# A change to a kernel

A Trainium2 kernel in raw Bass. Each change is traced through the code before it is run; then its result is given, and at the end why.

## The inputs

From the reference program:

~~~python
D_MODEL = 1024
BATCH = 1
SEQ = 512
DEPTH = 2
DEC_BATCH = 8
DEC_SEQ = 8
PAST_LEN = 4096
PAGE_SIZE = 128
D_MIX = D_MODEL
D_LRU = D_MIX // 2
N_LRU_BLOCKS = 8
LRU_BLOCK = D_LRU // N_LRU_BLOCKS
CONV_W = 4
LRU_C = 8.0
D_GLA = D_MIX - D_LRU
GLA_HEADS = 4
GLA_DV = D_GLA // GLA_HEADS
GLA_DK = GLA_DV // 2
GLA_RANK = 16
GLA_NORMALIZER = 16.0
GLA_CHUNK = 64
D_FF = 2816
EPS = 1e-6
IN_WIDTHS = (D_LRU, D_LRU, GLA_HEADS * GLA_DK, GLA_HEADS * GLA_DK, D_GLA, D_GLA, GLA_RANK)
IN_SPLITS = tuple(int(s) for s in np.cumsum(IN_WIDTHS)[:-1])
D_IN = int(sum(IN_WIDTHS))
kernel_name = "hymba_rglru_gla_macaron_decode_step"
_drawn_inputs = setup_inputs
def setup_inputs(seed: int = 0) -> dict:
    key = jax.random.key(seed)
    ks = jax.random.split(key, 24)
    f32 = jnp.float32
    nrm = lambda k, shape, s: (jax.random.normal(k, shape, f32) * s)
    a0 = jax.random.uniform(ks[15], (DEPTH, D_LRU), f32, 0.9, 0.999)
    return {
        'x_prompt': nrm(ks[0], (BATCH, SEQ, D_MODEL), 1.0),
        'x_sample': nrm(ks[1], (DEC_BATCH, DEC_SEQ, D_MODEL), 1.0),
        'state_lru_h': nrm(ks[2], (DEPTH, DEC_BATCH, D_LRU), 0.5),
        'state_lru_conv': nrm(ks[3], (DEPTH, DEC_BATCH, CONV_W - 1, D_LRU), 1.0),
        'state_gla': nrm(ks[4], (DEPTH, DEC_BATCH, GLA_HEADS, GLA_DK, GLA_DV), 0.5),
        'norm_pre': 1.0 + nrm(ks[5], (DEPTH, 3, D_MODEL), 0.05),
        'norm_post': 1.0 + nrm(ks[6], (DEPTH, 3, D_MODEL), 0.05),
        'w_ffn_gate': nrm(ks[7], (DEPTH, 2, D_MODEL, D_FF), D_MODEL ** -0.5),
        'w_ffn_up': nrm(ks[8], (DEPTH, 2, D_MODEL, D_FF), D_MODEL ** -0.5),
        'w_ffn_down': nrm(ks[9], (DEPTH, 2, D_FF, D_MODEL), D_FF ** -0.5),
        'w_in': nrm(ks[10], (DEPTH, D_MODEL, D_IN), D_MODEL ** -0.5),
        'conv_w': nrm(ks[11], (DEPTH, CONV_W, D_LRU), CONV_W ** -0.5),
        'conv_b': nrm(ks[12], (DEPTH, D_LRU), 0.01),
        'lru_wa': nrm(ks[13], (DEPTH, N_LRU_BLOCKS, LRU_BLOCK, LRU_BLOCK), LRU_BLOCK ** -0.5),
        'lru_ba': nrm(ks[14], (DEPTH, D_LRU), 0.01),
        'lru_wx': nrm(ks[16], (DEPTH, N_LRU_BLOCKS, LRU_BLOCK, LRU_BLOCK), LRU_BLOCK ** -0.5),
        'lru_bx': nrm(ks[17], (DEPTH, D_LRU), 0.01),
        'lru_lambda': jnp.log(a0) - jnp.log1p(-a0),
        'lru_norm': 1.0 + nrm(ks[18], (DEPTH, D_LRU), 0.05),
        'gla_w_gate': nrm(ks[19], (DEPTH, GLA_RANK, GLA_HEADS * GLA_DK), GLA_RANK ** -0.5),
        'gla_b_gate': nrm(ks[20], (DEPTH, GLA_HEADS * GLA_DK), 0.01),
        'gla_norm': 1.0 + nrm(ks[21], (DEPTH, GLA_DV), 0.05),
        'w_out': nrm(ks[22], (DEPTH, D_MIX, D_MODEL), D_MIX ** -0.5),
    }
def setup_inputs(seed=0):
    import zlib
    import numpy as np
    out = dict(_drawn_inputs(seed))
    spreads = {}
    factors = {'lru_ba': 21.501, 'lru_bx': 8.0, 'gla_b_gate': 8.0}
    for name, (base, spread) in spreads.items():
        noise = np.random.default_rng([zlib.crc32(name.encode()), seed]).standard_normal(out[name].shape)
        drawn = base * np.exp(spread * noise) if base else spread * noise
        out[name] = __import__('jax').numpy.asarray(drawn.astype(out[name].dtype))
    for name, factor in factors.items():
        out[name] = (out[name] * factor).astype(out[name].dtype)
    return out
~~~

## The kernel

This version passes the check below. Parts that the changes do not touch are left out, as marked.

~~~python
import itertools
from contextlib import ExitStack
import concourse.bass as bass
from concourse import mybir
F32 = mybir.dt.float32
F32R = mybir.dt.float32r
U8 = mybir.dt.uint8
ALU = mybir.AluOpType
ACT = mybir.ActivationFunctionType
P = 128
D = 1024
DT = D // P
L = 2
SEQ = 512
NB, NS = 8, 8
G = 2
PT = SEQ // G
SG = NB // G
ST = SG * NS
T = PT + ST
# ... lines 21 to 23 left out
STARTS = (0, 8, 15)
LAST = len(CHUNKS) - 1
DL = 512
LT = DL // P
# ... lines 28 to 31 left out
HEADS = 4
DK, DV = 64, 128
PR = 2
RANK = 16
C = 128
LEVELS = [4, 8, 16, 32, 64]
EPS = 1e-6
TC = 96
NTC = T // TC
# ... lines 41 to 44 left out
PRE, POST, CONVW, CONVB, BA, BX, LAM, LNORM, GB, GNORM, NPAR = 0, 24, 48, 64, 68, 72, 76, 80, 84, 86, 87
# ... lines 46 to 56 left out
T_QUERIES = (6, 14, 18)
T_TRANSPOSES = (8, 16, 24)
# ... lines 59 to 65 stand in the diff
    def __init__(self, kind, l, g, f=0, c=0):
        self.kind, self.l, self.g, self.f, self.c = kind, l, g, f, c
        self.mixer = 2 * l + g
        self.first = 0
# ... lines 70 to 77 left out
    at = 0
    for s in order:
        s.first = at
# ... lines 81 to 84 left out
    return next(s.first for s in STAGES if (s.kind, s.l, s.g, s.f, s.c) == (kind, l, g, f, c))
# ... lines 86 to 99 left out
    name = SOURCES[u][0]
    return CHUNKS[int(name[3])] if name.startswith("w_d") else DT
# ... lines 102 to 109 stand in the diff
        while any(own == g for own, _ in self.live):
            mine = [(own, work) for own, work in self.live if own == g]
            over = [work for _, work in mine if next(work, "end") == "end"]
            self.live = [(own, work) for own, work in self.live if not any(work is o for o in over)]
class Steps:
    def __init__(self, eng, sem):
        self.eng, self.sem, self.made = eng, sem, 0
    def mark(self, ins):
        self.made += 1
        ins.then_inc(self.sem, 1)
        return self.made
    def after(self, made=None):
        self.eng.wait_ge(self.sem, self.made if made is None else made)
# ... lines 123 to 126 left out
def program(nc, a, ctx):
    cursor = [(nc.sbuf_base + 31) // 32 * 32]
    def sb(name, shape, dt=F32):
        size = 1 if dt == U8 else 4
        for n in shape[1:]:
            size *= n
        t = nc.alloc_sbuf_tensor_at(name, shape, dt, offset=cursor[0])
        cursor[0] += (size + 31) // 32 * 32
        assert cursor[0] <= nc.sbuf_usable_end, (name, cursor[0])
        return t
# ... lines 137 to 161 left out
    cols = sb("cols", [TC, 5 * NTC])
    inv = sb("inv", [TC, STATS * NTC])
    split = sb("split", [TC, 2, STATS * NTC], F32R)
    total = sb("total", [TC, NTC])
    epsv = [sb(f"epsv{g}", [TC, NTC]) for g in range(G)]
    minus_half = sb("minus_half", [TC, 5 * NTC])
    par = sb("par", [P, L * NPAR])
# ... lines 169 to 178 stand in the diff
    ident = sb("ident", [P, P])
    masks = sb("masks", [P, 6, C], U8)
    seqmask = sb("seqmask", [ST, SG])
# ... lines 182 to 188 left out
    wg2 = sb("wg2", [2 * RANK, L, PR * P])
    sc = sb("sc", [P, HEADS, C])
    scs = sb("scs", [ST, HEADS, ST])
    S = sb("S", [P, PR, DV])
    S0 = sb("S0", [P, SG, PR, DV])
    qkv = sb("qkv", [P, 2 * PR + HEADS, T])
    qk, vT = qkv[:, 0:2 * PR, :], qkv[:, 2 * PR:, :]
    bc = sb("bc", [P, PR, T])
    gT = sb("gT", [P, HEADS, T])
    oT = sb("oT", [P, HEADS, T])
# ... lines 199 to 202 left out
    dec, kf, vt, ket, kem = [], [], [], [], []
    for g in range(G):
        cursor[0] = operand_at[g]
        dec_at = cursor[0]
        dec.append(sb(f"dec{g}", [P, PR, NSL, C]))
        kf.append(sb(f"kf{g}", [P, PR, NSL - 1, C]))
        vt.append(sb(f"vt{g}", [P, HEADS * DV]))
        ket.append(sb(f"ket{g}", [P, PR * P]))
        assert cursor[0] <= operand_at[g] + 2 * DT * T * 4
# ... lines 212 to 218 stand in the diff
            t.append(sb(f"{k}{g}", [P, T]))
        gd.append(sb(f"gd{g}", [2 * RANK, T]))
        assert cursor[0] <= result_at[g] + DT * T * 4
        cursor[0] = result_at[g]
# ... lines 223 to 229 stand in the diff
    cursor[0] = hid_at
    gates = sb("gates", [P, LT, 2 * P])
# ... lines 232 to 237 stand in the diff
    def sem(name):
        return ctx.enter_context(nc.semaphore(name))
    x_landed = [[sem(f"x_landed{g}{k}") for k in range(4)] for g in range(G)]
    par_landed, const_landed, wgd_landed, gates_landed = (sem(k) for k in ("par_landed", "const_landed", "wgd_landed", "gates_landed"))
    raw_landed = [sem(f"raw_landed{s}") for s in range(RING)]
    hi_ready, lo_ready, unit_done, out_taken, out_taken_act = (
# ... lines 244 to 250 stand in the diff
    y_scaled, y_normed = [sem(f"y_scaled{g}") for g in range(G)], [sem(f"y_normed{g}") for g in range(G)]
    x_ready = [sem(f"x_ready{g}") for g in range(G)]
    x_by_dve = [sem(f"x_by_dve{g}") for g in range(G)]
    warm_ready = sem("warm_ready")
    hh_ready = [sem(f"hh_ready{g}") for g in range(G)]
    hl_ready = [sem(f"hl_ready{g}") for g in range(G)]
    dve_step, act_step, pool_step = sem("dve_step"), sem("act_step"), sem("pool_step")
    head_placed, tail_kept, ig_ready, h_kept = (sem(k) for k in ("head_placed", "tail_kept", "ig_ready", "h_kept"))
    xc_ready, ratio_ready, h_ready, lru_out = (sem(k) for k in ("xc_ready", "ratio_ready", "h_ready", "lru_out"))
    gates_done, i_ready, logs_ready, root_ready, gelu_ready = (
        sem(k) for k in ("gates_done", "i_ready", "logs_ready", "root_ready", "gelu_ready"))
    gd_done, gd_ready, logit_done, soft_ready, bc_ready = (sem(k) for k in ("gd_done", "gd_ready", "logit_done", "soft_ready", "bc_ready"))
    dec_e, dec_x, keys_ready, qf_ready, qe_ready = (sem(k) for k in ("dec_e", "dec_x", "keys_ready", "qf_ready", "qe_ready"))
    vt_done, ke_done, vt_kept, ke_kept = (sem(k) for k in ("vt_done", "ke_done", "vt_kept", "ke_kept"))
    narrow_done, wide_done, sc_ready, odd_done, o_done, o_kept, su_done, s_ready = (
        sem(k) for k in ("narrow_done", "wide_done", "sc_ready", "odd_done", "o_done", "o_kept", "su_done", "s_ready"))
    kem_ready, s_zero, s0_landed, s_stored, s0_stored = (sem(k) for k in ("kem_ready", "s_zero", "s0_landed", "s_stored", "s0_stored"))
    lru_squared, head_squared, g_ready, og_ready, val_ready = (
        sem(k) for k in ("lru_squared", "head_squared", "g_ready", "og_ready", "val_ready"))
# ... lines 270 to 301 left out
    def pair_at(slot, late=0):
# ... lines 303 to 319 left out
    def _(e):
        for u in range(RING):
# ... lines 322 to 324 left out
                    e.dma_start(x[0][:, 2 * k:2 * k + 2, :], a["xT"][:, 2 * k:2 * k + 2, 0, :]).then_inc(x_landed[0][k], 16)
# ... lines 326 to 332 stand in the diff
        e.dma_start(wgd[:, :, :], a["w_gd"]).then_inc(wgd_landed, 16)
        for s in STAGES:
            i = s.mixer
            n = {"ffn": 2 * CHUNKS[s.c] + DT, "win": 20, "wout": DT}[s.kind]
            for k in range(n):
                u = s.first + k
# ... lines 339 to 363 left out
    def _(e):
        sides = Sides()
        last_use = []
        kept = [0]
        event = [0]
        group_event = [0, 0]
        def unit(u, xh, xl, hidden=None, operands=None):
# ... lines 371 to 375 left out
            for kt in range(KT):
# ... lines 377 to 380 left out
                for part, (w, t) in enumerate([(w_h, xh), (w_h, xl), (w_l, xh)]):
# ... lines 382 to 390 stand in the diff
            if last_use:
                e.wait_ge(*last_use[-1])
        def token_sums(g, normed=None, final=False):
            sums_free()
            if final:
                e.wait_ge(sq_used[g], (DT - 1) * group_event[g] + DT - 2)
                columns(ssum[g], True, False)
                e.wait_ge(sq_ready[g], DT * (group_event[g] + 1))
                columns(sq[g][(DT - 1) % 2], False, True).then_inc(cols_ready, 1)
            else:
                e.wait_ge(sq_used[g], (DT - 1) * (group_event[g] + 1))
                columns(ssum[g], True, True).then_inc(cols_ready, 1)
# ... lines 403 to 416 left out
        def spread_quick():
            e.wait_ge(inv_ready, event[0])
            for t in range(NTC):
                mm = e.matmul(psS[:, 0, t * TC:(t + 1) * TC], inv[:, t:t + 1].broadcast_to([TC, P]), ident[0:TC, 0:TC],
# ... lines 421 to 471 left out
        def recurrence(s):
            i, g = s.mixer, s.g
            for slot in range(R_END):
                if slot == 1:
                    low_rank(s)
                t = slot // R_PERIOD
                if slot % R_PERIOD == 3 and t < LT:
                    q = LT * i + t
                    e.wait_ge(xc_ready, q + 1)
                    if q:
                        e.wait_ge(i_ready, q)
                    if t == 0:
                        e.wait_ge(gates_landed, 16 * (i + 1))
                        if i:
                            e.wait_ge(val_ready, 8 * i)
                    for gate_of in (0, 1):
                        mm = e.matmul(psM[:, gate_of, 0:T], gates[:, t, gate_of * P:(gate_of + 1) * P], xc[g][:, :], start=True, stop=True)
                    mm.then_inc(gates_done, 1)
                if slot == 4:
                    e.wait_ge(gd_ready, i + 1)
                    for pr in range(PR):
                        mm = e.matmul(psM[:, 2 + pr, 0:T], wg2[:, s.l, pr * P:(pr + 1) * P], gd[g][:, :], start=True, stop=True)
                    mm.then_inc(logit_done, 1)
                yield
        def scores(s, c):
# ... lines 497 to 499 left out
            K = kf[g]
# ... lines 501 to 505 left out
            for pr in range(PR):
                for v, m in enumerate(narrow):
                    for odd in (0, 1):
                        rows = slice(DK * odd, DK * odd + DK)
                        q = qf[rows, pr, 1 + v, 0:n].rearrange("p (b m) -> p b m", m=2 * m)[:, :, m:2 * m]
                        mm = e.matmul(psM[0:n, 2 + odd, pr * 256 + v * (n // 2):pr * 256 + (v + 1) * (n // 2)], K[rows, pr, v, 0:n], q,
                                      start=(pr == 0 and v == 0), stop=True, skip_group_check=True)
            mm.then_inc(narrow_done, 1)
            for pr in range(PR):
                for odd in (0, 1):
                    rows = slice(DK * odd, DK * odd + DK)
                    mm = e.matmul(psM[0:n, odd, pr * 256:pr * 256 + n], K[rows, pr, nl, 0:n], qf[rows, pr, 0, 0:n],
                                  start=(pr == 0), stop=True, skip_group_check=True)
                    if nl == 5:
                        mm = e.matmul(psM[:, odd, pr * 256 + n:pr * 256 + n + n // 2], K[rows, pr, 4, :], qf[rows, pr, 5, n // 2:n],
                                      start=False, stop=True, skip_group_check=True)
            mm.then_inc(wide_done, 1)
        def transposes(s, c):
            i, g = s.mixer, s.g
            cc = 3 * i + c
            t0, n, nl = chunk_shape(c)
# ... lines 527 to 533 left out
            for h in range(HEADS):
                mm = e.transpose(psM[0:n, 0, h * DV:(h + 1) * DV], vT[:, h, t0:t0 + n], ident[:, :])
            mm.then_inc(vt_done, 1)
            e.wait_ge(keys_ready, 2 * cc + 2)
            for pr in range(PR):
                mm = e.transpose(psM[0:n, 1, pr * P:(pr + 1) * P], kf[g][:, pr, nl + 1, 0:n], ident[:, :])
            mm.then_inc(ke_done, 1)
        def outputs(s, c):
            i, g = s.mixer, s.g
            cc = 3 * i + c
            t0, n, nl = chunk_shape(c)
            sample = c == 2
            e.wait_ge(sc_ready, cc + 1)
            e.wait_ge(vt_kept, cc + 1)
            e.wait_ge(qe_ready, cc + 1)
            if sample:
                e.wait_ge(s0_landed, 16 * (i + 1))
            elif cc:
# ... lines 552 to 572 stand in the diff
            i, g = s.mixer, s.g
            n = chunk_shape(c)[1]
            if c < 2:
                for h in range(HEADS):
                    rows = slice(DK * (h % 2), DK * (h % 2) + DK)
                    mm = e.matmul(psM[rows, 0, (h // 2) * DV:(h // 2 + 1) * DV], ket[g][0:n, h * DK:(h + 1) * DK],
                                  vt[g][0:n, h * DV:(h + 1) * DV], start=(h < 2), stop=True, skip_group_check=True)
            else:
                e.wait_ge(kem_ready, i + 1)
                for b in range(SG):
                    for h in range(HEADS):
                        rows = slice(DK * (h % 2), DK * (h % 2) + DK)
                        at = (b * PR + h // 2) * DV
                        mm = e.matmul(psM[rows, at // 512, at % 512:at % 512 + DV], kem[g][:, b, h * DK:(h + 1) * DK],
                                      vt[g][0:n, h * DV:(h + 1) * DV], start=(at % 512 == 0), stop=True, skip_group_check=True)
            mm.then_inc(su_done, 1)
        def attention(s):
            i, g = s.mixer, s.g
            for slot in range(T_VALUES + 2):
                for c, at in enumerate(T_TRANSPOSES):
                    if slot == at:
                        transposes(s, c)
                for c, at in enumerate(T_SCORES):
                    if slot == at:
                        scores(s, c)
# ... lines 598 to 626 stand in the diff
        warm = hidh[:, 0:2, :].rearrange("p a t -> p (a t)")
        stay_warm(WARM_UP)
# ... lines 629 to 631 left out
        for s in STAGES:
# ... lines 633 to 636 left out
            for k in range(n):
# ... lines 638 to 641 left out
                    need = (hl_ready[g], operand_round(s) - DT)
                unit(s.first + k, hh[g], hl[g], operands=need)
# ... lines 644 to 650 stand in the diff
            if s.kind == "ffn":
                for m in range(DT):
                    unit(s.first + n + m, hidh, hidl, hidden=hidden_before(s) if m == 0 else None)
# ... lines 654 to 661 left out
    def _(e):
        sides = Sides()
        steps = Steps(e, act_step)
        event = [0]
# ... lines 666 to 668 left out
        def hi(u):
            if u < UNITS:
                width = depth(u) * P
# ... lines 672 to 684 left out
        def keep_sums(width, bare=False):
            event[0] += 1
            e.wait_ge(cols_ready, event[0])
            if event[0] > 1:
                e.wait_ge(inv_ready, event[0] - 1)
            if floors[0]:
                e.wait_ge(floor_kept, floors[0])
            if bare:
                e.activation(cols[:, 0:width], psS[0:TC, 0, 288:288 + width], ACT.Copy).then_inc(cols_kept, 1)
            else:
                e.activation(cols[:, 0:width], psS[0:TC, 0, 288:288 + width], ACT.Identity, bias=epsc[0:TC, :]).then_inc(cols_kept, 1)
# ... lines 696 to 799 left out
        def factors(s, c):
            g = s.g
            cc = 3 * s.mixer + c
            t0, n, nl = chunk_shape(c)
# ... lines 804 to 813 left out
        def keep_transposes(s, c):
# ... lines 815 to 820 left out
            e.activation(vt[g][0:n, :], psM[0:n, 0, :], ACT.Copy).then_inc(vt_kept, 1)
            e.wait_ge(ke_done, cc + 1)
            e.activation(ket[g][0:n, :], psM[0:n, 1, 0:PR * P], ACT.Copy).then_inc(ke_kept, 1)
        def keep_outputs(s, c):
# ... lines 825 to 834 stand in the diff
                if slot == 0:
                    e.wait_ge(*taken(s.first + W_IN_ORDER.index(19)))
                    e.activation(gT[:, :, :], gT[:, :, :], ACT.Silu).then_inc(g_ready, 1)
                for c, at in enumerate(T_FACTORS):
# ... lines 839 to 843 left out
                for c, at in enumerate(T_OUTPUTS):
                    if slot == at + 1:
                        keep_outputs(s, c)
                if slot == T_SUMS - 1:
# ... lines 848 to 859 stand in the diff
                        e.wait_ge(su_done, 3 * i + 3)
                    e.activation(hh[g][:, k, :], val[g][k % VALS][:, :], ACT.Copy).then_inc(mix_hh, 1)
# ... lines 862 to 889 left out
        for s in STAGES:
# ... lines 891 to 893 left out
            if s.kind == "ffn":
                for j in range(CHUNKS[s.c]):
# ... lines 896 to 901 left out
                    e.activation(hidh[:, j, :], hid[:, :], ACT.Copy).then_inc(hidh_ready, 1)
                    hi(u + 1 + HI_AHEAD)
                    sides.step()
                for m in range(DT):
                    u = s.first + 2 * CHUNKS[s.c] + m
                    if s.c == 0:
                        e.wait_ge(unit_done, u + 1)
                        e.activation(y[g][:, m, :], bank(u), ACT.Copy).then_inc(out_taken_act, 1)
                    if s.c == LAST:
                        e.wait_ge(*taken(u))
                        scale_result(s, m, y[g][:, m, :]).then_inc(y_scaled[g], 1)
# ... lines 913 to 919 stand in the diff
                sides.start(g, attention(s))
            else:
                for m in range(DT):
                    u = s.first + m
# ... lines 924 to 935 left out
    def _(e):
        sides = Sides()
        steps = Steps(e, dve_step)
        event = [0]
# ... lines 940 to 943 left out
        def lo(u):
            if lows[0] == u < UNITS:
                lows[0] += 1
                width = depth(u) * P
# ... lines 948 to 950 left out
        def take(u, out, by, scale=None):
# ... lines 952 to 954 left out
            else:
                e.scalar_tensor_tensor(out, bank(u), scale, by, ALU.mult, ALU.mult).then_inc(out_taken, 1)
        def diagonal(by):
            k = len(spread_of)
            if k >= 2:
                e.wait_ge(spread_done, spread_of[k - 2])
            e.tensor_tensor(diag[k % 2][:, :, :, :], ident[0:TC, 0:TC].unsqueeze(1).unsqueeze(1).broadcast_to([TC, 2, NTC, TC]),
                            by.unsqueeze(3).broadcast_to([TC, 2, NTC, TC]), ALU.mult).then_inc(diag_ready, 1)
            spreads[0] += 1
            spread_of.append(spreads[0])
        def token_diagonal(quick=False):
            if quick:
                event[0] += 1
                spreads[0] += 1
                return
# ... lines 970 to 976 stand in the diff
        def rescale(g, m, n):
# ... lines 978 to 980 left out
            e.tensor_tensor(tiles, tiles, psS[:, 0, 0:T].unsqueeze(1).broadcast_to([P, n, T]), ALU.mult).then_inc(y_normed[g], 1)
        def add_pair(g, k):
            tiles = x[g][:, 2 * k:2 * k + 2, :]
            e.tensor_tensor(tiles, tiles, y[g][:, 2 * k:2 * k + 2, :], ALU.add).then_inc(x_by_dve[g], 1)
        def keep_rstd(out):
            e.wait_ge(spread_done, spreads[0])
            e.tensor_copy(out[:, :], psS[:, 0, 0:T]).then_inc(stat_free, 1)
# ... lines 988 to 1145 left out
        def state(s, c):
            g = s.g
            cc = 3 * s.mixer + c
            t0, n, nl = chunk_shape(c)
            e.wait_ge(su_done, cc + 1)
            for pr in range(PR):
                ins = e.scalar_tensor_tensor(S[:, pr, :], S[:, pr, :], eb[g][:, pr, t0 + n - 1:t0 + n], psM[:, 0, pr * DV:(pr + 1) * DV],
                                             ALU.mult, ALU.add)
            ins.then_inc(s_ready, 1)
        def attention(s):
            i, g = s.mixer, s.g
            for slot in range(T_VALUES + DT // 2):
# ... lines 1158 to 1174 left out
                if slot == T_TRANSPOSES[2] + 1:
                    e.wait_ge(ke_kept, 3 * i + 3)
                    e.wait_ge(qe_ready, 3 * i + 3)
                    e.tensor_tensor(kem[g][:, :, :], ket[g][0:ST, :].unsqueeze(1).broadcast_to([ST, SG, PR * P]),
                                    seqmask[:, :].unsqueeze(2).broadcast_to([ST, SG, PR * P]), ALU.mult).then_inc(kem_ready, 1)
                if slot == T_OUTPUTS[2] + 1:
                    e.wait_ge(o_done, 3 * i + 3)
                    last = eb[g][:, :, PT:T].rearrange("p r (b t) -> p b r t", t=NS)[:, :, :, NS - 1:NS]
                    scaled = steps.mark(e.tensor_tensor(S0[:, :, :, :], S0[:, :, :, :], last.broadcast_to([P, SG, PR, DV]), ALU.mult))
                if slot == T_OUTPUTS[2] + 2:
                    steps.after(scaled)
# ... lines 1186 to 1200 stand in the diff
                    if k >= VALS:
                        e.wait_ge(mix_hl, 8 * i + k - VALS + 1)
                    if k < LT:
                        if k == 0:
                            e.wait_ge(spread_done, before + 1)
                            e.wait_ge(lru_squared, i + 1)
                            e.wait_ge(cols_ready, event[0])
                        e.scalar_tensor_tensor(to[:, :], lruo[:, k, :], col(par, s.l * NPAR + LNORM + k), psS[:, 0, 0:T],
                                               ALU.mult, ALU.mult).then_inc(val_ready, 1)
                    else:
# ... lines 1211 to 1214 left out
                        e.scalar_tensor_tensor(to[:, :], gT[:, h, :], col(par, s.l * NPAR + GNORM), psM[:, h, 0:T],
                                               ALU.mult, ALU.mult).then_inc(val_ready, 1)
# ... lines 1217 to 1219 left out
        for m in range(DT):
            operand_lo(0, 0, 0, m)
# ... lines 1222 to 1228 stand in the diff
        e.wait_ge(setup_p, 1)
        def decay_rates():
            lam = par[:, :].rearrange("p (l k) -> p l k", l=L)[:, :, LAM:LAM + LT]
            t = [spt[:, k, :].rearrange("p (l k) -> p l k", l=L) for k in range(6)]
            made = 1
            def then(ins):
                nonlocal made
                made += 1
                ins.then_inc(setup_v, 1)
                e.wait_ge(setup_v, made)
            for slot in range(19):
                if slot == 13:
                    for l in range(L):
                        for st, f in enumerate((0.5, 1.0, 0.5)):
                            at = l * NPAR + POST + st * DT
                            ins = e.tensor_scalar(ph[:, l * 24 + st * DT:l * 24 + (st + 1) * DT], par[:, at:at + DT], f, None, ALU.mult)
# ... lines 1245 to 1260 left out
                if slot == 18:
                    e.wait_ge(wgdh_ready, 1)
                    for l in range(L):
                        ins = e.tensor_tensor(wgp[:, l, :, RANK:], wgd[:, l, :].rearrange("p (k r) -> p k r", r=RANK),
# ... lines 1265 to 1269 left out
        for s in STAGES:
# ... lines 1271 to 1273 left out
            if s.kind == "ffn":
# ... lines 1275 to 1286 left out
                for m in range(DT):
                    u = s.first + 2 * CHUNKS[s.c] + m
                    if s.c:
                        e.wait_ge(unit_done, u + 1)
                        if s.c == 1 and m == 0:
                            e.wait_ge(*taken(first_unit("ffn", s.l, g, s.f, 0) + 2 * CHUNKS[0] + DT - 1))
                        e.tensor_tensor(y[g][:, m, :], bank(u), y[g][:, m, :], ALU.add).then_inc(out_taken, 1)
# ... lines 1294 to 1300 stand in the diff
                    if n < LT:
# ... lines 1302 to 1307 left out
                        e.tensor_tensor(xlp[:, XP:XA].rearrange("p (b t) -> p b t", t=XS)[:, :, CW - 1:XS],
                                        psD[:, u % BANKS, PT:T].rearrange("p (b t) -> p b t", t=NS),
                                        rstd[g][:, PT:T].rearrange("p (b t) -> p b t", t=NS), ALU.mult).then_inc(out_taken, 1)
# ... lines 1311 to 1330 left out
    def _(e):
        sides = Sides()
        steps = Steps(e, pool_step)
        event = [0]
# ... lines 1335 to 1343 left out
        def root(width, floor=None, keep=None, quick=False):
            event[0] += 1
            e.wait_ge(cols_kept, event[0])
            if last_read:
                e.wait_ge(*last_read[-1])
            of = cols
            if floor is not None:
                of = total
                e.wait_ge(floor_kept, kept[0])
                steps.mark(e.tensor_tensor(total[:, :], cols[:, 0:NTC], epsv[floor][:, :], ALU.add))
                steps.after()
            power = e.tensor_tensor(inv[:, 0:width], of[:, 0:width], minus_half[:, 0:width], ALU.pow)
            if quick:
                power.then_inc(inv_ready, 1)
                spreads[0] += 1
                last_read.append((spread_done, spreads[0]))
            else:
                steps.mark(power)
                steps.after()
                steps.mark(e.tensor_copy(split[:, 0, 0:width], inv[:, 0:width]))
                steps.after()
                e.tensor_tensor(split[:, 1, 0:width], inv[:, 0:width], split[:, 0, 0:width].bitcast(F32), ALU.subtract).then_inc(inv_ready, 1)
                made = width // NTC
                spreads[0] += made
                diags[0] += made
                last_read.append((diag_ready, diags[0]))
            if keep is not None:
                e.tensor_scalar(epsv[keep][:, :], cols[:, 0:NTC], EPS, None, ALU.mult).then_inc(floor_kept, 1)
                kept[0] += 1
# ... lines 1373 to 1421 left out
        def recurrence(s):
            i, l, g = s.mixer, s.l, s.g
            for slot in range(R_END + 6):
                if slot == 0:
                    if g == 0:
                        if l:
                            e.wait_ge(s_stored, 16 * l)
                        e.memset(S[:, :, :], 0.0).then_inc(s_zero, 1)
                t = slot // R_PERIOD
                if slot % R_PERIOD == 1 and t < LT:
                    out = state_out[:, l * LT + t, :]
                    e.wait_ge(*taken(s.first + R_PERIOD * t))
                    e.tensor_copy(tail[:, t, :] if g == 0 else out[:, O_CP:O_CS], xlp[:, PT:XP])
                    e.tensor_copy(out[:, O_CS:O_HP].rearrange("p (b t) -> p b t", t=CW - 1)[:, SG * g:SG * g + SG, :], xls[:, :, NS:XS])\
                        .then_inc(tail_kept, 1)
                if slot % R_PERIOD == 2 and t < LT - 1:
                    e.wait_ge(tail_kept, LT * i + t + 1)
                    head(s, t + 1)
                t = (slot - 5) // R_PERIOD
                if slot >= 5 and (slot - 5) % R_PERIOD == 0 and t < LT:
                    e.wait_ge(i_ready, LT * i + t + 1)
                    e.tensor_tensor(ig[g][:, :], ig[g][:, :], xc[g][:, :], ALU.mult).then_inc(ig_ready, 1)
                t = (slot - 8) // R_PERIOD
                if slot >= 8 and (slot - 8) % R_PERIOD == 0 and t < LT:
                    out = state_out[:, l * LT + t, :]
                    e.wait_ge(h_ready, LT * i + t + 1)
                    e.tensor_copy(hlast[:, t:t + 1] if g == 0 else out[:, O_HP:O_HS], oT[:, t, PT - 1:PT])
                    e.tensor_copy(out[:, O_HS + SG * g:O_HS + SG * g + SG], oT[:, t, PT:T].rearrange("p (b t) -> p b t", t=NS)[:, :, NS - 1])\
                        .then_inc(h_kept, 1)
                yield
# ... lines 1452 to 1483 left out
        def queries(s, c, pr):
            g = s.g
            cc = 3 * s.mixer + c
            t0, n, nl = chunk_shape(c)
# ... lines 1488 to 1490 left out
            e.tensor_tensor(qf[:, pr, 0:nl + 1, 0:n], dec[g][:, pr, 0:nl + 1, 0:n],
                            qk[:, pr, t0:t0 + n].unsqueeze(1).broadcast_to([P, nl + 1, n]), ALU.mult).then_inc(qf_ready, 1)
        def queries_state(s, c):
            g = s.g
            cc = 3 * s.mixer + c
            t0, n, nl = chunk_shape(c)
# ... lines 1497 to 1503 stand in the diff
                for c, at in enumerate(T_EXPONENTS):
                    if at <= slot < at + (4 if c < 2 else 1):
                        exponents(s, c, slot - at)
                for c, at in enumerate(T_QUERIES):
# ... lines 1508 to 1512 left out
                    if slot == at + 1 and c < 2:
# ... lines 1514 to 1522 stand in the diff
                if slot == T_SUMS + 2:
                    e.tensor_tensor(gT[:, 2:4, :], gT[:, 2:4, :], oT[:, 2:4, :], ALU.mult).then_inc(og_ready, 1)
                for k in pair_at(slot, 1):
                    e.wait_ge(mix_hh, 8 * i + k + 1)
                    e.tensor_tensor(hl[g][:, k, :], val[g][k % VALS][:, :], hh[g][:, k, :].bitcast(F32), ALU.subtract).then_inc(mix_hl, 1)
# ... lines 1528 to 1538 stand in the diff
        e.memset(tinyc[:, :], TINY)
        e.memset(minus_half[:, :], -0.5)
        e.memset(sc[:, :, :], 0.0)
        e.memset(scs[:, :, :], 0.0).then_inc(setup_p, 1)
# ... lines 1543 to 1546 left out
        for s in STAGES:
# ... lines 1548 to 1550 left out
            if s.kind == "ffn":
# ... lines 1552 to 1557 left out
                for m in range(DT):
                    if s.c == LAST and not (last_stage(s) and m == DT - 1):
                        add_square(g, m)
# ... lines 1561 to 1567 stand in the diff
            else:
                for m in range(DT):
# ... lines 1570 to 1575 left out
def layouts(x_prompt, x_sample, state_lru_h, state_lru_conv, state_gla, norm_pre, norm_post, w_ffn_gate, w_ffn_up,
# ... lines 1577 to 1599 left out
    masks = np.zeros((P, 6, C), f)
# ... lines 1601 to 1607 left out
    out = {
        "xT": np.stack(xg).reshape(G, T, DT, P).transpose(3, 2, 0, 1),
        "w_gu": gu.reshape(-1, P, D),
        "w_in": wi[:, W_IN_ORDER].reshape(-1, P, D),
        "w_gd": w_in[:, :, 20 * P:].reshape(L, DT, P, RANK).transpose(2, 0, 1, 3).reshape(P, L, DT * RANK),
        "w_g2": np.concatenate([gla_w_gate.transpose(1, 0, 2)] * 2),
        "w_ax": gates.reshape(L, P, LT, 2 * P),
        "w_out": units(w_out).reshape(-1, P, D),
        "par": par.reshape(P, L * NPAR),
# ... lines 1617 to 1623 stand in the diff
        rows = slice(STARTS[c] * P, (STARTS[c] + n) * P)
        out[f"w_d{c}"] = units(w_ffn_down[:, :, rows, :]).reshape(-1, P, n * P)
    return out
OUTPUTS = {"yT": (P, DT, G, T), "states": (P, L * LT, NST), "gla_p": (L, P, PR, DV), "gla_s": (L, P, NB, PR, DV)}
def kernel(**inputs):
    import numpy as np
# ... lines 1630 to 1645 left out
~~~

## The check

Each version is built for the chip and then run in the instruction-level simulator with its race detector on. The run must end, and the outputs must be finite and agree with the reference within bounds. A version can fail by a data race, a semaphore race, a deadlock, NaN or inf, wrong values, a read of memory that it has not written, or a refusal by the build. The simulator fills memory that was never written with NaN and refuses most reads of bytes that still belong to an earlier tile.

## Change 1, to the kernel above

~~~diff
--- before.py
+++ after.py
@@ -59,7 +59,8 @@
 T_SCORES = (10, 18, 26)
 T_OUTPUTS = (13, 21, 28)
 T_SUMS = 31
-T_VALUES = T_SUMS + 5
+T_LRU_SUM = 15
+T_VALUES = T_SUMS + 4
 STATS = 1 + HEADS
 VALS = 4
 class Stage:
@@ -102,8 +103,8 @@
 class Sides:
     def __init__(self):
         self.live = []
-    def start(self, g, work):
-        self.live.append((g, work))
+    def start(self, g, work, first=False):
+        self.live.insert(0 if first else len(self.live), (g, work))
     def step(self):
         self.live = [(g, work) for g, work in self.live if next(work, "end") != "end"]
     def finish(self, g):
@@ -169,10 +170,9 @@
     ph = sb("ph", [P, L * 24])
     sp8 = sb("sp8", [P, L * LT])
     nsp8 = sb("nsp8", [P, L * LT])
-    spt = sb("spt", [P, 6, L * LT])
     ones = sb("ones", [P, P], F32R)
-    means = sb("means", [P, 1])
-    pick = sb("pick", [P, STATS, STATS])
+    means = sb("means", [P, 3])
+    half = sb("half", [P, 2])
     qkvs = sb("qkvs", [P, 2 * PR + HEADS])
     epsc = sb("epsc", [P, 1])
     tinyc = sb("tinyc", [P, 1])
@@ -212,7 +212,7 @@
         cursor[0] = dec_at
         kem.append(sb(f"kem{g}", [ST, SG, PR * P]))
     xc, rg, ig, tau, aa, l1, l2 = ([], [], [], [], [], [], [])
-    squares, val, eb, qe, gd, rows = [], [], [], [], [], []
+    squares, val, eb, qe, qpad, gd = [], [], [], [], [], []
     for g in range(G):
         cursor[0] = result_at[g]
         for t, k in zip((xc, rg, ig, tau, aa, l1, l2), ("xc", "rg", "ig", "tau", "aa", "l1", "l2")):
@@ -223,7 +223,7 @@
         squares.append(sb(f"squares{g}", [P, 4, T]))
         eb.append(sb(f"eb{g}", [P, PR, T]))
         qe.append(sb(f"qe{g}", [P, PR, C]))
-        rows.append(sb(f"rows{g}", [STATS, T]))
+        qpad.append(sb(f"qpad{g}", [P, PR, SG, 2, NS]))
         assert cursor[0] <= result_at[g] + DT * T * 4
         cursor[0] = result_at[g]
         val.append([sb(f"val{g}{s}", [P, T]) for s in range(VALS)])
@@ -232,6 +232,7 @@
     cursor[0] = result_at[1]
     maskf = sb("maskf", [P, 6, C])
     wgd = sb("wgd", [P, L, DT * RANK])
+    spt = sb("spt", [P, 6, L * LT])
     psD = ctx.enter_context(nc.psum_tensor("psD", [P, BANKS, 512], F32))
     psS = ctx.enter_context(nc.psum_tensor("psS", [P, 1, 512], F32))
     psM = ctx.enter_context(nc.psum_tensor("psM", [P, 4, 512], F32))
@@ -244,7 +245,7 @@
         sem(k) for k in ("hi_ready", "lo_ready", "unit_done", "out_taken", "out_taken_act"))
     silu_ready, hidh_ready, hidl_ready = (sem(k) for k in ("silu_ready", "hidh_ready", "hidl_ready"))
     setup_v, setup_a, setup_p, wgdh_ready, wgdl_ready = (sem(k) for k in ("setup_v", "setup_a", "setup_p", "wgdh_ready", "wgdl_ready"))
-    rows_ready, rows_kept = sem("rows_ready"), sem("rows_kept")
+    lru_summed = sem("lru_summed")
     sq_ready, sq_used = [sem(f"sq_ready{g}") for g in range(G)], [sem(f"sq_used{g}") for g in range(G)]
     cols_ready, cols_kept, inv_ready, diag_ready, spread_done, stat_free = (
         sem(k) for k in ("cols_ready", "cols_kept", "inv_ready", "diag_ready", "spread_done", "stat_free"))
@@ -326,7 +327,7 @@
             if u == 1:
                 e.dma_start(ident[:, :], a["ident"]).then_inc(ident_landed, 16)
         for t, src in ((maskf, "masks"), (seqmask, "seqmask"), (cont, "cont"), (sth, "st_h"), (stc, "st_conv"),
-                       (wg2, "w_g2")):
+                       (wg2, "w_g2"), (half, "half")):
             e.dma_start(t[:], a[src]).then_inc(const_landed, 16)
         for k in range(4):
             e.dma_start(x[1][:, 2 * k:2 * k + 2, :], a["xT"][:, 2 * k:2 * k + 2, 1, :]).then_inc(x_landed[1][k], 16)
@@ -382,9 +383,9 @@
                     mm = e.matmul(out, w[:, kt * P:(kt + 1) * P], t[:, kt, :],
                                   start=(kt == 0 and part == 0), stop=(kt == KT - 1 and part == 2))
             mm.then_inc(unit_done, 1)
-        def columns(src, first, stop):
+        def columns(src, first, stop, k=0, at=0):
             for t in range(NTC):
-                mm = e.matmul(psS[0:TC, 0, 288 + t:289 + t], src[:, t * TC:(t + 1) * TC], means[:, :],
+                mm = e.matmul(psS[0:TC, 0, 288 + at + t:289 + at + t], src[:, t * TC:(t + 1) * TC], means[:, k:k + 1],
                               start=(first and t == 0), stop=stop, skip_group_check=True)
             return mm
         def sums_free():
@@ -552,21 +553,25 @@
                 e.wait_ge(s_ready, cc)
             if c == 0 and g == 0:
                 e.wait_ge(s_zero, s.l + 1)
-            for odd in (1, 0):
+            if sample:
+                for h in range(HEADS):
+                    e.matmul(psM[:, 2, h * ST:(h + 1) * ST], vt[g][0:n, h * DV:(h + 1) * DV], scs[0:n, 2 * (h % 2) + h // 2, 0:n],
+                             start=(h == 0), stop=False, skip_group_check=True)
+                heads = psM[:, 2, 0:HEADS * ST].rearrange("p (r o b t) -> p r o b t", r=PR, o=2, b=SG)
                 for pr in range(PR):
-                    h = 2 * pr + odd
-                    mm = e.matmul(psM[:, 2 + odd, pr * C:pr * C + n], vt[g][0:n, h * DV:(h + 1) * DV],
-                                  (scs if sample else sc)[0:n, 2 * odd + pr, 0:n], start=(pr == 0), stop=False, skip_group_check=True)
-                if odd and sample:
-                    mm.then_inc(odd_done, 1)
-            if sample:
-                e.wait_ge(odd_done, i + 1)
-            for pr in range(PR):
-                for b in range(SG if sample else 1):
+                    for b in range(SG):
+                        mm = e.matmul(heads[:, pr, :, b, :], S0[:, b, pr, :], qpad[g][:, pr, b, :, :],
+                                      start=False, stop=True, skip_group_check=True)
+            else:
+                for odd in (1, 0):
+                    for pr in range(PR):
+                        h = 2 * pr + odd
+                        e.matmul(psM[:, 2 + odd, pr * C:pr * C + n], vt[g][0:n, h * DV:(h + 1) * DV], sc[0:n, 2 * odd + pr, 0:n],
+                                 start=(pr == 0), stop=False, skip_group_check=True)
+                for pr in range(PR):
                     for odd in (0, 1):
                         rows = slice(DK * odd, DK * odd + DK)
-                        state, at, width = (S0[rows, b, pr, :], b * NS, NS) if sample else (S[rows, pr, :], 0, n)
-                        mm = e.matmul(psM[:, 2 + odd, pr * C + at:pr * C + at + width], state, qe[g][rows, pr, at:at + width],
+                        mm = e.matmul(psM[:, 2 + odd, pr * C:pr * C + n], S[rows, pr, :], qe[g][rows, pr, 0:n],
                                       start=False, stop=True, skip_group_check=True)
             mm.then_inc(o_done, 1)
         def states(s, c):
@@ -598,29 +603,23 @@
                 for c, at in enumerate(T_OUTPUTS):
                     if slot == at:
                         outputs(s, c)
+                    if slot == at + (c == 2):
                         states(s, c)
                 if slot == T_SUMS:
                     sums_free()
-                    e.wait_ge(lru_squared, i + 1)
-                    for t in range(LT):
-                        e.matmul(psS[0:STATS, 0, 0:T], pick[:, 0, :], squares[g][:, t, :], start=(t == 0), stop=False)
+                    e.wait_ge(lru_summed, i + 1)
+                    columns(squares[g][:, 0, :], True, True, 1)
                     e.wait_ge(head_squared, i + 1)
                     for h in range(HEADS):
-                        mm = e.matmul(psS[0:STATS, 0, 0:T], pick[:, 1 + h, :], vT[:, h, :], start=False, stop=(h == HEADS - 1))
-                    mm.then_inc(rows_ready, 1)
-                if slot == T_SUMS + 1:
-                    e.wait_ge(rows_kept, i + 1)
-                    for t in range(NTC):
-                        mm = e.transpose(psS[0:TC, 0, 288 + t * STATS:288 + (t + 1) * STATS], rows[g][:, t * TC:(t + 1) * TC],
-                                         ident[0:STATS, 0:STATS])
+                        mm = columns(vT[:, h, :], False, True, 2, (1 + h) * NTC)
                     mm.then_inc(cols_ready, 1)
                     event[0] += 1
                     last_use.append((val_ready, 8 * i + LT))
-                if slot == T_SUMS + 4:
+                if slot == T_SUMS + 3:
                     spread_one()
                     e.wait_ge(s_ready, 3 * i + 3)
                 for h in range(HEADS):
-                    if slot == T_SUMS + 4 + (h + 1) // 2:
+                    if slot == T_SUMS + 3 + (h + 1) // 2:
                         spread(psM[:, h, 0:T])
                 yield
         e.wait_ge(warm_ready, 1)
@@ -644,7 +643,7 @@
                 if s is STAGES[0] and k == 2:
                     sides.start(1, first_norm(1))
                 if s.kind == "win" and k == 0:
-                    sides.start(g, recurrence(s))
+                    sides.start(g, recurrence(s), True)
                 sides.step()
                 if k == 2 and s.kind == "ffn" and s.c == 0:
                     sides.finish(g)
@@ -825,10 +824,13 @@
             cc = 3 * s.mixer + c
             t0, n, nl = chunk_shape(c)
             e.wait_ge(o_done, cc + 1)
-            for odd in (0, 1):
-                ins = e.activation(oT[:, :, :].rearrange("p (r o) t -> p r o t", o=2)[:, :, odd, t0:t0 + n],
-                                   psM[:, 2 + odd, 0:PR * C].rearrange("p (r t) -> p r t", r=PR)[:, :, 0:n], ACT.Copy)
-            ins.then_inc(o_kept, 1)
+            if c == 2:
+                e.activation(oT[:, :, t0:t0 + n], psM[:, 2, 0:HEADS * ST].rearrange("p (h t) -> p h t", h=HEADS), ACT.Copy).then_inc(o_kept, 1)
+            else:
+                for odd in (0, 1):
+                    ins = e.activation(oT[:, :, :].rearrange("p (r o) t -> p r o t", o=2)[:, :, odd, t0:t0 + n],
+                                       psM[:, 2 + odd, 0:PR * C].rearrange("p (r t) -> p r t", r=PR)[:, :, 0:n], ACT.Copy)
+                ins.then_inc(o_kept, 1)
         def attention(s):
             i, g = s.mixer, s.g
             for slot in range(T_VALUES + DT // 2):
@@ -848,12 +850,7 @@
                     e.wait_ge(o_kept, 3 * i + 3)
                     e.activation(vT[:, :, :], oT[:, :, :], ACT.Square).then_inc(head_squared, 1)
                 if slot == T_SUMS:
-                    e.wait_ge(rows_ready, i + 1)
-                    if i:
-                        e.wait_ge(cols_kept, event[0])
-                    e.activation(rows[g][:, :], psS[0:STATS, 0, 0:T], ACT.Identity, bias=epsc[0:STATS, :]).then_inc(rows_kept, 1)
-                if slot == T_SUMS + 1:
-                    keep_sums(STATS * NTC, True)
+                    keep_sums(STATS * NTC)
                 for k in pair_at(slot):
                     e.wait_ge(val_ready, 8 * i + k + 1)
                     if k == 0:
@@ -913,7 +910,7 @@
                     hi(u + HI_AHEAD)
                     sides.step()
             elif s.kind == "win":
-                sides.start(g, recurrence(s))
+                sides.start(g, recurrence(s), True)
                 for k in range(20):
                     hi(s.first + k + HI_AHEAD)
                     sides.step()
@@ -970,7 +967,7 @@
             inverse_ready()
             diagonal(split[:, :, 0:NTC].bitcast(F32))
         def stat_diagonal(k):
-            diagonal(split[:, :, :].bitcast(F32).rearrange("p s (t k) -> p s t k", k=STATS)[:, :, :, k])
+            diagonal(split[:, :, k * NTC:(k + 1) * NTC].bitcast(F32))
         def inverse_ready():
             event[0] += 1
             e.wait_ge(inv_ready, event[0])
@@ -1186,15 +1183,15 @@
                     e.wait_ge(su_done, 3 * i + 3)
                     s0 = S0[:, :, :, :].rearrange("p b r v -> p (b r v)")
                     e.tensor_tensor(s0, s0, psM[:, 0:2, :].rearrange("p o n -> p (o n)"), ALU.add).then_inc(s_ready, 1)
-                if slot == T_SUMS + 3:
+                if slot == T_SUMS + 2:
                     inverse_ready()
                     before = spreads[0]
                     stat_diagonal(0)
                     stat_diagonal(1)
-                if slot == T_SUMS + 4:
+                if slot == T_SUMS + 3:
                     stat_diagonal(2)
                     stat_diagonal(3)
-                if slot == T_SUMS + 5:
+                if slot == T_SUMS + 4:
                     stat_diagonal(4)
                 for k in pair_at(slot):
                     to = val[g][k % VALS]
@@ -1222,7 +1219,7 @@
         lo(1)
         lo(2)
         lo(3)
-        e.wait_ge(const_landed, 16 * 6)
+        e.wait_ge(const_landed, 16 * 7)
         e.wait_ge(ident_landed, 16)
         token_diagonal(True)
         keep_rstd(rstd[0])
@@ -1294,7 +1291,7 @@
                     lo(u + LO_AHEAD)
                     sides.step()
             elif s.kind == "win":
-                sides.start(g, recurrence(s))
+                sides.start(g, recurrence(s), True)
                 for k in range(20):
                     u = s.first + k
                     n = W_IN_ORDER[k]
@@ -1497,7 +1494,14 @@
             if cc:
                 e.wait_ge(o_done, cc)
             e.wait_ge(dec_x, cc + 1)
-            e.tensor_tensor(qe[g][:, :, 0:n], qk[:, 0:PR, t0:t0 + n], eb[g][:, :, t0:t0 + n], ALU.mult).then_inc(qe_ready, 1)
+            if c == 2:
+                for odd in (0, 1):
+                    ins = e.scalar_tensor_tensor(qpad[g][:, :, :, odd, :], qk[:, 0:PR, t0:t0 + n].rearrange("p r (b t) -> p r b t", t=NS),
+                                                 half[:, odd:odd + 1], eb[g][:, :, t0:t0 + n].rearrange("p r (b t) -> p r b t", t=NS),
+                                                 ALU.mult, ALU.mult)
+            else:
+                ins = e.tensor_tensor(qe[g][:, :, 0:n], qk[:, 0:PR, t0:t0 + n], eb[g][:, :, t0:t0 + n], ALU.mult)
+            ins.then_inc(qe_ready, 1)
         def attention(s):
             i, g = s.mixer, s.g
             for slot in range(T_VALUES + DT // 2 + 1):
@@ -1514,9 +1518,14 @@
                         queries(s, c, 1)
                     if slot == at + 2 and c < 2:
                         queries_state(s, c)
+                if slot == T_LRU_SUM:
+                    e.wait_ge(lru_squared, i + 1)
+                    steps.mark(e.tensor_tensor(squares[g][:, 0:2, :], squares[g][:, 0:2, :], squares[g][:, 2:4, :], ALU.add))
+                    steps.after()
+                    e.tensor_tensor(squares[g][:, 0, :], squares[g][:, 0, :], squares[g][:, 1, :], ALU.add).then_inc(lru_summed, 1)
+                if slot == T_SUMS:
+                    root(STATS * NTC)
                 if slot == T_SUMS + 1:
-                    root(STATS * NTC)
-                if slot == T_SUMS:
                     e.wait_ge(g_ready, i + 1)
                     e.wait_ge(o_kept, 3 * i + 3)
                     e.tensor_tensor(gT[:, 0:2, :], gT[:, 0:2, :], oT[:, 0:2, :], ALU.mult)
@@ -1528,11 +1537,8 @@
                 yield
         e.memset(hidh[:, 0:2, :].bitcast(F32), 1.0).then_inc(warm_ready, 1)
         e.memset(ones[:, :].bitcast(F32), 1.0)
-        e.memset(means[:, :], 1.0 / D)
-        for k in range(STATS):
-            e.memset(pick[:, k, k:k + 1], 1.0 / (DV if k else DL))
-            if k < STATS - 1:
-                e.memset(pick[:, k:k + 2, :].rearrange("p a b -> p (a b)")[:, k + 1:k + 1 + STATS], 0.0)
+        for k, width in enumerate((D, DL, DV)):
+            e.memset(means[:, k:k + 1], 1.0 / width)
         e.memset(qkvs[:, 0:PR], DK ** -0.5)
         e.memset(qkvs[:, PR:], 1.0)
         e.memset(epsc[:, :], EPS)
@@ -1561,7 +1567,7 @@
                     sides.step()
             elif s.kind == "win":
                 head(s, 0)
-                sides.start(g, recurrence(s))
+                sides.start(g, recurrence(s), True)
                 for k in range(20):
                     sides.step()
                 sides.start(g, attention(s))
@@ -1617,7 +1623,7 @@
         "st_h": state_lru_h.reshape(L, NB, LT, P).transpose(3, 0, 2, 1).reshape(P, L * LT, NB),
         "st_conv": state_lru_conv.reshape(L, NB, CW - 1, LT, P).transpose(4, 0, 3, 1, 2).reshape(P, L * LT, NB, CW - 1),
         "st_gla": state_gla.reshape(L, NB, PR, P, DV).transpose(0, 3, 1, 2, 4),
-        "ident": np.eye(P, dtype=f), "masks": masks,
+        "ident": np.eye(P, dtype=f), "masks": masks, "half": np.repeat(np.eye(2, dtype=f), DK, axis=0),
         "seqmask": np.repeat(np.eye(SG, dtype=f), NS, axis=0), "cont": cont,
     }
     for c, n in enumerate(CHUNKS):
~~~

### Trace

1. Hunks in order.
   - Constants: T_VALUES goes from 36 to 35; T_LRU_SUM=15 is new.
   - `Sides.start` can insert first; all four engines' `recurrence(s)` calls pass True.
   - `spt` moves to `result_at[1]`, `pick` and `rows` go, `means` becomes [P,3], and `half` and `qpad` are new.
   - `rows_ready`/`rows_kept` go; `lru_summed` is new.
   - The `half` load makes seven constant loads.
   - `columns` takes k and at.
   - Sample `outputs` uses psM bank 2 alone, drops `odd_done`, and `states(2)` moves one slot later.
   - The statistics go straight to psS 288.., one slot earlier.
   - `keep_outputs`, `keep_sums`, `stat_diagonal` and DVE slots follow; the const wait becomes 16*7.
   - Pool gets padded queries, the squares sum at slot 15 and `root` at T_SUMS.
   - `means` memsets and the `half` array are new.

2. Space in the result region, 8*288*4 = 9216 bytes. squares 0..4608, eb ..6912, qe ..7936, qpad 2*4*2*8*4 = 512 bytes to 8448. The assert holds. The permanent area shrinks by `spt` and `pick`.

3. What did qpad's bytes hold? xc..l2 occupy 0..8064 in steps of 1152 and gd 8064..9216, so qpad covers the last 128 bytes of l2 and 384 of gd. qe already takes l2's first 1024 bytes from chunk 0. gd is read by the matmuls ending in `logit_done`, from which bc, the decays and `dec_x` descend; `queries_state` waits on `dec_x`. The next writer of y[g] comes after the mixer's outputs. The printed lines give an order.

4. spt lies after maskf (3072) and wgd (1024), at 4096..4288 of y[1]'s region. Can it be overwritten before `decay_rates` ends? wgd, in the same region, is read at slot 18, the last of its 19 slots. spt's uses are inside that same routine. Its lifetime is bounded by wgd's.

5. `half`: np.repeat(eye(2),64,axis=0) is [128,2], matching the tile. Seven DMAs give 112, and DVE waits 16*7. Pool reads it only after `dec_x`, deep in the chain that follows DVE's setup. A const_landed wait in an omitted line with the old count would be a danger; none is printed.

6. Padded query operands: output `qpad[:, :, :, odd, :]` and both inputs are [P,2,4,8], partition plus three dims, all SBUF fp32. half is a [P,1] scalar. For odd=0 partitions 64..127 become zero, for odd=1 partitions 0..63. Both halves are written, so nothing stays unwritten. One increment sits on the second instruction, so `qe_ready` still counts one per chunk.

7. Sample outputs. HEADS*ST = 128 columns. h=0 starts and clears the bank bits; h=1..3 find clear bits in columns 32, 64, 96 and overwrite, as the Trainium skill's PSUM page says. Then `heads[:, pr, :, b, :]` is [P,2,8], columns (2pr+o)*32+8b+t, with moving [P,2,8] and stationary S0[:,b,pr,:], K=128. pr=0,b=0 reaches 0..7 and 32..39; pr=1,b=3 reaches 88..95 and 120..127. All bits are set, so it adds. The zero half separates the two heads correctly. scs index 2*(h%2)+h//2 equals the old 2*odd+pr.

8. Does dropping `odd_done` expose a row-tile collision in bank 2? Formerly the state matmul on rows 64..127 wrote the same bank as a K=32 values matmul, behind the `odd_done` wait. The state matmul now uses all 128 rows, which includes the rows of the K=32 tile, so they are not disjoint row tiles that can run side by side; TensorE matmuls start and finish in order. Closed. The prompt branch keeps its old matmuls.

9. `keep_outputs` reads bank 2 as (h t), 128 columns, into oT[:, :, 256:288]; h order matches. `states(2)` at slot 29 writes banks 0 and 1; DVE waits `su_done` at slot 30. DVE's S0 scaling at 29 waits `o_done`, so it follows the reads.

10. Statistics. NTC=3. columns(squares 0) writes 288..290 with start at t=0; the other two overwrite. Heads write from 288+(1+h)*3, ending at 302, start False with bits clear. The total is 15 columns = STATS*NTC. means column 1 is 1/512, column 2 is 1/128. keep_sums without bare adds EPS as the rows copy did. `split[:, :, k*NTC:(k+1)*NTC]` matches the new order.

11. Squares sum: Pool waits `lru_squared`, adds tiles 2..3 into 0..1, marks, waits, adds tile 1 into 0, and increments `lru_summed`. PE waits i+1 before reading. val shares those bytes, but its first write waits `spread_done`, which follows PE's read. Closed. Can Pool hang at slot 15? That needs ACT's squares to depend on later Pool work; the increment is in omitted lines. Recurrence started 20 units earlier, which makes such a dependence unlikely.

12. Shifted slots: head_squared at ACT 30, PE columns 31, ACT keep 31, Pool root 31, DVE diagonals 0,1 at 33, PE spreads at 34. DVE diagonal 2 at 34 waits spread of 0, on PE at 34; diagonal 4 at 35 waits spread 2 on PE at 35. PE's last spread is slot 36, inside range(37). The distance between stages is kept or consistently shortened on all engines, and the event counters advance together. Pool's gT products at 32 and 33 precede the k>=4 values.

13. Recurrence first: at slot 3 PE waits `val_ready` 8*i. Were attention i-1 still due to issue its spreads in that very round, this would hang. The stage order is omitted. The shared qkv, gT and oT tiles make an overlap of two mixers improbable, and all four engines insert alike.

14. Weighing: arithmetic, layout and semaphore counts close. What remains is the unseen stage order and the location of `lru_squared`. The riskiest new access is Pool's in-place write of squares beside val; `lru_summed` before columns, then `spread_done` before val, closes it. The forecast is a pass.

Verdict before the run: it passes the check (chance of passing: 77 in 100).

### Result

The version was refused by the build.

~~~text
ValueError: I-27616: Engine Pool is invalid for TensorScalarPtr instruction. Must be DVE. A scalar_tensor_tensor runs only on the Vector engine (DVE), and the compiler refuses the program. Use nc.vector.scalar_tensor_tensor
  line 1567, in _: sides.step()
  line 109, in step: self.live = [(g, work) for g, work in self.live if next(work, "end") != "end"]
  line 1516, in attention: queries_state(s, c)
  line 1499, in queries_state: ins = e.scalar_tensor_tensor(qpad[g][:, :, :, odd, :], qk[:, 0:PR, t0:t0 + n].rearrange("p r (b t) -> p r b t", t=NS),
~~~

## Trying a fix

The build refuses line 1499: `e.scalar_tensor_tensor` in `queries_state`, reached from Pool's `attention` at line 1516, is an instruction that only DVE may run. Change 1 set it off by replacing the chunk-2 `e.tensor_tensor` product with two fused ones, `qk` times `half[:, odd:odd+1]` times `eb`, while leaving them on Pool. The repair has to form the same padded queries from instructions Pool accepts. The plain product can go into `qe[g][:, :, 0:n]`, as before the change. After a wait for it, two `tensor_tensor` multiplications by a broadcast column of `half` can fill `qpad`. A pointer-scalar `tensor_scalar` could meet the same `TensorScalarPtr` refusal. Moving the work to DVE would add a cross-engine handshake. No other printed Pool line uses the refused call.

~~~diff
--- before.py
+++ after.py
@@ -1496,8 +1496,9 @@
             e.wait_ge(dec_x, cc + 1)
             if c == 2:
+                steps.mark(e.tensor_tensor(qe[g][:, :, 0:n], qk[:, 0:PR, t0:t0 + n], eb[g][:, :, t0:t0 + n], ALU.mult))
+                steps.after()
                 for odd in (0, 1):
-                    ins = e.scalar_tensor_tensor(qpad[g][:, :, :, odd, :], qk[:, 0:PR, t0:t0 + n].rearrange("p r (b t) -> p r b t", t=NS),
-                                                 half[:, odd:odd + 1], eb[g][:, :, t0:t0 + n].rearrange("p r (b t) -> p r b t", t=NS),
-                                                 ALU.mult, ALU.mult)
+                    ins = e.tensor_tensor(qpad[g][:, :, :, odd, :], qe[g][:, :, 0:n].rearrange("p r (b t) -> p r b t", t=NS),
+                                          half[:, odd:odd + 1].unsqueeze(2).unsqueeze(3).broadcast_to([P, PR, SG, NS]), ALU.mult)
             else:
                 ins = e.tensor_tensor(qe[g][:, :, 0:n], qk[:, 0:PR, t0:t0 + n], eb[g][:, :, t0:t0 + n], ALU.mult)
~~~

All three instructions are of a kind that Pool already runs, and each operand has at most the partition plus three dims. `steps.mark` and `steps.after` order the product before its readers; the earlier `o_done` wait frees `qe`, and the last multiplication alone increments `qe_ready`, so its count is unchanged. No space is added. The remaining risk is a second fault hidden by the refusal: the reordered `recurrence`, the unseen `lru_squared` producer or an unprinted wait on `const_landed`. Chance of passing: 74 in 100.

The patched version passed the check.

The pass confirms that the refusal was the only fault the check finds in change 1; the patched version was not run on a chip. The patch cures the fault: Pool builds the same zero-padded operands from instructions it accepts. It gives up the fused form, so the sample chunk takes three Pool products and one wait in place of two products. That wait orders the first product before the two later ones, which read `qe`. None of the second faults named in the forecast appeared.

## Why change 1 failed

The deciding rule is the message's own: a `scalar_tensor_tensor` belongs to DVE alone. It is enforced while the instructions are being created, at the first call with `c == 2`, so no semaphore or value plays a part. Before the change these lines were safe because every chunk, the sample one included, used a Pool `tensor_tensor`, and the printed fused calls stood in the DVE program.

On a chip. The build refuses this version, so no program exists and nothing reaches a chip.

The trace in hindsight. Step 6 went wrong. It visited the faulty line and accepted it as "[P,2,4,8], partition plus three dims, all SBUF fp32", with `half` as "a [P,1] scalar". It checked shape, memory and dtype, and assumed without a check that Pool has this instruction. Before the run, the printed code showed that `queries_state` is a Pool function and that every other printed `scalar_tensor_tensor` (`take`, `state`, the `val` products) is in the DVE program. The printed Pool arithmetic is `tensor_tensor` or `tensor_scalar`. That pattern was a warning; the rule itself is stated in the message.

Step 14 forecast a pass, which was wrong. It named the in-place squares sum as the riskiest access, whereas the new instruction on Pool decided the result. The patched version keeps that sum unchanged and passes.

To carry over. When a change issues an instruction on an engine where the printed code never uses it, check that the engine has that instruction before checking shapes; `scalar_tensor_tensor` is refused on Pool and must be issued on DVE or split into instructions that Pool accepts.
